# A change to a kernel

A Trainium2 kernel in raw Bass. Each change is traced through the code before it is run; then its result is given, and at the end why.

## The inputs

From the reference program:

~~~python
D_MODEL = 1024
BATCH = 1
SEQ = 512
DEPTH = 2
CHUNK = 64
Q_BLOCK = 128
A_HEADS = 8
A_HEAD_DIM = 64
A_WIDTH = A_HEADS * A_HEAD_DIM
IDX_HEADS = 8
IDX_DIM = 64
TOPK_MAX = 256
B_HEADS = 8
B_Q_LORA = 384
B_KV_LORA = 256
B_NOPE = 64
B_ROPE = 32
B_QK = B_NOPE + B_ROPE
B_V = 64
B_WIDTH = B_HEADS * B_V
ROPE_BASE = 10000.0
REL_BUCKETS = 32
REL_MAX_DIST = 128
D_FF = 2816
CONV_W = 3
EPS = 1e-6
IN_SIZES = (A_WIDTH, A_WIDTH, A_WIDTH,
            IDX_HEADS * IDX_DIM, IDX_DIM, IDX_HEADS,
            B_Q_LORA, B_KV_LORA, B_ROPE,
            D_MODEL, D_MODEL)
IN_COLS = 3 * A_WIDTH + IDX_HEADS * IDX_DIM + IDX_DIM + IDX_HEADS + B_Q_LORA + B_KV_LORA + B_ROPE + 2 * D_MODEL
DEPTH_2 = 1
HEAD_DIM = 64
DIL_PATTERNS = ((128, 1), (512, 4), (2048, 16))
DIL_BLOCK = 128
B_KV_HEADS = 2
B_GROUP = B_HEADS // B_KV_HEADS
CMP_LEN = 32
CMP_STRIDE = 16
CMP_HIDDEN = 128
SEL_BLOCK = 64
SEL_TOPN = 16
SEL_Q_CHUNK = 64
CMP_OVERLAP = (1.0, 2.0, 2.0, 2.0, 1.0)
WIN_LEN = 512
def setup_inputs(seed=0):
    out = dict(first_inputs(seed))
    for name, value in second_inputs(seed + 1).items():
        if name != "x":
            out[name + "_2"] = value
    return out
def setup_inputs(seed=0):
    import zlib
    import numpy as np
    out = dict(_drawn_inputs(seed))
    spreads = {}
    factors = {'rel_bias': 4.186,
     'norm_mix': 2.941,
     'a_q_norm': 8.0,
     'a_k_norm': 8.0,
     'b_cq_norm': 8.0,
     'b_ckv_norm': 8.0,
     'b_q_norm': 8.0,
     'b_k_norm': 8.0,
     'b_gate': 8.0,
     'conv_b': 4.359,
     'norm1_g_2': 8.0,
     'rel_bias_2': 5.532,
     'cmp_k_b1_2': 23.528,
     'cmp_v_b1_2': 64.0,
     'norm2_g_2': 4.819,
     'norm_f_g_2': 7.439}
    for name, (base, spread) in spreads.items():
        noise = np.random.default_rng([zlib.crc32(name.encode()), seed]).standard_normal(out[name].shape)
        drawn = base * np.exp(spread * noise) if base else spread * noise
        out[name] = jnp.asarray(drawn.astype(out[name].dtype))
    for name, factor in factors.items():
        out[name] = (out[name] * factor).astype(out[name].dtype)
    return out
~~~

## The kernel

This version passes the check below. Parts that the changes do not touch are left out, as marked.

~~~python
from contextlib import ExitStack
import numpy as np
import concourse.bass as bass
from concourse import mybir
F32 = mybir.dt.float32
F32R = mybir.dt.float32r
ALU = mybir.AluOpType
ACT = mybir.ActivationFunctionType
P = 128
S = 512
D = 1024
DC = D // P
LAYERS = 2
HEADS = 8
HD = 64
# ... lines 16 to 18 left out
QK, ROPE = 96, 32
FF = 2816
FC = FF // P
QB = S // P
NCMP = S // 16 - 1
EPS = 1e-6
GELU_C = (2 / np.pi) ** 0.5
NSMALL = 3
XPARTS = 4
BIG = 1e30
TAKEN, CLOSED = -3e38, -2e38
WT = 8
# ... lines 31 to 33 left out
ARENA = 54
WIN = 2 * P * 2 + P
PC_MIX = 0
# ... lines 37 to 66 left out
C_N = C_EPS + 1
W1_BLOCKS = dict(qi=32, misc=8, ki=8, cq=24, ckv=16, qa=32, ka=32, va=32, uqr=6, uqn=12, kn=8, fill=6, vb=8, merge=192,
                 out=64, up=352, down=176, pad=16)
W1_TILES = sum(W1_BLOCKS.values()) // WT
# ... lines 71 to 93 left out
    for n, key in enumerate(BESIDE_INDEX):
# ... lines 95 to 105 left out
    for part, (first, n) in enumerate(HALVES):
# ... lines 107 to 118 left out
    for part, (first, n) in enumerate(HALVES):
# ... lines 120 to 134 left out
NORMS_START = [("mix", DC)]
NORMS_1 = [("ffn", DC), ("next", DC)]
NORMS_2 = [("n2", DC), ("nf", DC)]
class Section:
# ... lines 139 to 142 left out
        count = {"v": 0, "a": 0}
        for n, (key, eng) in enumerate(tiles):
# ... lines 145 to 148 left out
        self.count = count
        self.norm_index = {k: n for n, (k, _) in enumerate(norms)}
        self.norms = len(norms)
        self.turns = len(items)
        self.pairs = len(items) // 2
        self.groups = len([0 for n in range(self.pairs) if closes(items[2 * n])])
        self.tile_done = sem(name + "tile_done")
        self.taken = {"v": sem(name + "tile_taken_v"), "a": sem(name + "tile_taken_a")}
        self.square_ready = sem(name + "square_ready")
        self.square_added = sem(name + "square_added")
        self.square_used = sem(name + "square_used")
        self.root_ready = sem(name + "root_ready")
        self.corrected = sem(name + "corrected")
# ... lines 162 to 171 left out
    def wait_done(self, eng, L, key):
        eng.wait_ge(self.tile_done, L * self.tiles + self.index[key] + 1)
    def wait_taken(self, eng, L, key):
        who, c = self.release[self.index[key]]
        eng.wait_ge(self.taken[who], L * self.count[who] + c)
# ... lines 177 to 183 stand in the diff
    with ExitStack() as ctx:
        def sb(name, shape, dt=F32):
            return ctx.enter_context(nc.sbuf_tensor(name, shape, dt))
        def sem(name):
            return ctx.enter_context(nc.semaphore(name))
# ... lines 189 to 193 left out
        cst = sb("cst", [P, C_N])
        p1 = sb("p1", [P, P1_N])
        p2 = sb("p2", [P, P2_N])
        pos = sb("pos", [P, 2, 16, 2], F32R)
        sq = sb("sq", [P, 3, S])
        rstd = sb("rstd", [P, S])
        rows_lo = sb("rows_lo", [P, S], F32R)
        spread_r = sb("spread_r", [P, 4 * P], F32R)
        newton = sb("newton", [P, S])
        work = sb("work", [P, 6, S])
        small = sb("small", [P, 128])
        tab = sb("tab", [32, 3 * HEADS])
        ident_r = sb("ident_r", [P, P], F32R)
        with nc.sbuf_tensor("arena", [P, ARENA, S], F32) as arena:
            pass
        arena_r = sb("arena_r", [P, ARENA, S], F32R)
        psum = [ctx.enter_context(nc.psum_tensor(f"out_tile{i}", [P, S], F32)) for i in range(4)]
        turn = [ctx.enter_context(nc.psum_tensor(f"turned{i}", [P, S], F32)) for i in range(2)]
        stat = [ctx.enter_context(nc.psum_tensor(f"stat{i}", [P, S], F32)) for i in range(2)]
        def chunks(first, n):
            return arena[:, first:first + n, :]
        def parts(hi, lo, step=1):
            def at(k, cols=slice(0, S), rows=slice(0, P)):
                return arena_r[rows, hi(k) if callable(hi) else hi + k * step, cols], \
                    arena_r[rows, lo(k) if callable(lo) else lo + k * step, cols]
            return at
        qa, ka, va, vb = chunks(0, 4), chunks(4, 4), chunks(8, 4), chunks(12, 4)
        h_mix = parts(16, 24)
        qn, qr, kn, kr = chunks(16, 4), chunks(20, 2), chunks(22, 4), chunks(26, 2)
        turned1 = chunks(28, 2 * SLOTS)
        qi, ki = chunks(32, 4), chunks(36, 1)
        misc, kr_all = chunks(37, 1), chunks(38, 1)
        rows_hi = arena_r[:, 39, :]
        cq, ckv = parts(40, 43), parts(46, 48)
# ... lines 228 to 231 left out
        mix_rstd = chunks(53, 1)
        y_a = parts(4, 0)
        y_b = parts(22, 16)
        h_ffn = parts(32, 40)
        merged = parts(lambda k: 8 + k, lambda k: 20 + k if k < 2 else 24 + k)
        hid = (0, 12)
        aq, ak, av, bq = chunks(0, 4), chunks(4, 4), chunks(8, 4), chunks(12, 4)
        kc, vc = parts(32, 34), parts(36, 38)
        gelu = parts(40, 42)
        k_cmp, v_cmp = chunks(44, 1), chunks(45, 1)
        gates = arena[:, 46, 0:QB * 24].rearrange("p (b n) -> p b n", n=24)
        ksl, kw, v2 = chunks(47, 2), chunks(49, 2), chunks(51, 2)
        turned2 = chunks(16, 2 * SLOTS)
# ... lines 245 to 252 stand in the diff
        cos, sin = cols(cst, C_COS, S), cols(cst, C_SIN, S)
        eps = cols(cst, C_EPS)
# ... lines 255 to 257 left out
        START = Section(sem, "start_", 1, [], NORMS_START, [])
        A = Section(sem, "one_", LAYERS, plan_first(), NORMS_1, ITEMS_1)
        B = Section(sem, "two_", 1, plan_second(), NORMS_2, ITEMS_2)
        landed = [sem(f"weights_landed{i}") for i in range(RING)]
        weights_begun = sem("weights_begun")
        load_x = [sem(f"load_x{i}") for i in range(XPARTS)]
        load_cst = sem("load_cst")
        load_p1 = sem("load_p1")
        load_p2 = sem("load_p2")
        load_small = sem("load_small")
        rows_done = sem("rows_done")
        rows_ready = sem("rows_ready")
        rows_kept = sem("rows_kept")
# ... lines 271 to 287 left out
        normed_hi = sem("normed_hi")
        h_ready = sem("h_ready")
# ... lines 290 to 293 left out
        hid_done = sem("hid_done")
# ... lines 295 to 306 left out
        def plain(eng):
            eng.sem_inc(waited, 1)
        @block.sync
        def _(sp):
            total = LAYERS * W1_TILES + W2_TILES
# ... lines 312 to 317 stand in the diff
                for s in range(RING):
                    sp.wait_ge(weights_split, i * RING + (s - RING + 1))
                    sp.dma_start(ring[:, s, :], stream[i * RING + s]).then_inc(landed[s], 16)
            for s in range(RING):
                sp.wait_ge(landed[s], 16 * (total // RING))
            for c in range(DC):
                sp.wait_ge(out_ready, c + 1)
                sp.dma_start(out_t[:, c, :], arena[:, c, :]).then_inc(out_done, 16)
            sp.wait_ge(out_done, 16 * DC)
        @block.tensor
        def _(pe):
            state = {"block": 0, "begin": False}
            def matmul(out, lhs, rhs, start, stop, **kw):
                for n, (l, r) in enumerate(((lhs[1], rhs[0]), (lhs[0], rhs[1]), (lhs[0], rhs[0]))):
                    ins = pe.matmul(out, l, r, start=start and n == 0, stop=stop and n == 2, **kw)
                    if state["begin"]:
                        ins.then_inc(weights_begun, 1)
                        state["begin"] = False
                return ins
            def stage(sec, L, tiles, base):
                def weight(i=None, per=0, wide=1):
                    b = state["block"]
                    state["block"] += wide
                    n, at = b // WT, slice(b % WT * P, (b % WT + wide) * P)
                    if b % WT == 0:
                        value = L * tiles + (base + n + 1)
                        if i is not None:
                            value = value + i * per
                        pe.wait_ge(weights_split, value)
                        state["begin"] = True
                    return w_hi[:, n % SPLIT, at], w_lo[:, n % SPLIT, at]
                def bank(key):
                    n = sec.tile_no(key)
                    if n >= 4:
                        eng, c = sec.release[n - 4]
                        pe.wait_ge(sec.taken[eng], L * sec.count[eng] + c)
                    return psum[n % 4]
                def linear(key, rhs, nk, m=P, ready=None, signal=h_ready):
                    ps = bank(key)
                    for k in range(nk):
                        w = weight()
                        if ready is not None:
# ... lines 360 to 365 stand in the diff
                            beside[k]()
                        w = weight(wide=4)
                        for b in range(QB):
                            ps = bank((name, b)) if k == 0 else psum[sec.tile_no((name, b)) % 4]
                            ins = matmul(ps[:, 0:width], lhs(k, slice(b * P, (b + 1) * P)), [part[:, 0:width] for part in w], start=(k == 0),
                                         stop=(k == nk - 1))
                            if k == nk - 1:
# ... lines 373 to 381 stand in the diff
                    for k in range(n):
# ... lines 383 to 412 left out
                def row_sums():
                    return latent_sums, head_sums, rope_sums, spread_rows
                def attention(score, values, turned, keys):
                    items, group = sec.items, 0
                    for i in range(sec.pairs + LAG_PV):
# ... lines 418 to 431 left out
                        if i >= LAG_PV:
# ... lines 433 to 439 left out
                            for k in range(nk):
                                for e in range(2):
                                    ins = pe.matmul(stat[group % 2][e * HD:(e + 1) * HD, b * P:(b + 1) * P],
                                                    values(pair[e], k),
                                                    turned[0:width, 2 * (m % SLOTS) + e, k * P:(k + 1) * P],
                                                    start=(opens(pair[0]) and k == 0),
                                                    stop=(closes(pair[0]) and k == nk - 1), skip_group_check=True)
# ... lines 447 to 474 stand in the diff
                A.wait_taken(pe, L, ("misc",))
                plain(pe)
                for b in range(QB):
                    ins = pe.transpose(ps[:, b * 32:(b + 1) * 32], misc[0:32, 0, b * P:(b + 1) * P], ident[0:32, 0:32])
                ins.then_inc(A.tile_done, 1)
                A.wait_taken(pe, L, ("ki",))
# ... lines 481 to 535 left out
                def score1(banks, pair):
# ... lines 537 to 560 left out
                    for e in range(2):
                        pe.matmul(banks[e][:, keys], ident_r[:, :], sel_r[:, b - 1, keys], start=False, stop=True)\
                          .then_inc(A.tile_done, 1)
# ... lines 564 to 567 left out
                pe.wait_ge(A.pv_taken, L * A.groups + A.groups)
                plain(pe)
# ... lines 570 to 597 stand in the diff
                    state["begin"] = False
                    pe.nop().then_inc(weights_begun, 1)
                pe.wait_ge(A.taken["a"], L * A.count["a"] + A.count["a"])
                pe.wait_ge(A.taken["v"], L * A.count["v"] + A.count["v"])
# ... lines 602 to 612 stand in the diff
                ps = bank(key)
                B.wait_taken(pe, 0, last)
                for k in range(16):
                    w = weight()
                    at = 2 * k % 16 * 32 + 2 * k // 16
# ... lines 618 to 672 left out
            pe.wait_ge(B.pv_taken, B.groups)
            plain(pe)
            linear_and_norm(lambda j: ("out", j), y_2, DC, "n2")
            for part, (first, n) in enumerate(HALVES):
                n0 = B.tile_no(("gate", first))
# ... lines 678 to 711 stand in the diff
                row = P * (WIN - 1)
                src = bass.AP(tensor=scratch.tensor, offset=t * HEADS * row + P - 1,
                              ap=[[WIN - 2, P], [row, HEADS], [1, S]])
                act.dma_start(dst[:, :, :], src).then_inc(signal, 16)
# ... lines 716 to 730 left out
            def row_root_of(L, norm, rows=P):
                n = ROW_NORMS.index(norm)
                act.wait_ge(row_used, L * len(SQUARES) + SQUARE_AT[dict(lat=("ckv", 1), qk=("ka", 3), b=("kn", 3))[norm]] + 1)
# ... lines 734 to 738 left out
                act.activation(newton[0:rows, :], rstd[0:rows, :], ACT.Square).then_inc(row_root, 1)
# ... lines 740 to 746 stand in the diff
                items = sec.items
                for n in range(len(items) + 2 * LAG_TURN):
# ... lines 749 to 754 left out
                    if n >= 2 * LAG_TURN:
# ... lines 756 to 760 left out
                        rows, w = (NCMP, P) if kind == "cmp" else (P, (b + 1) * P)
                        act.activation(turned[0:rows, m % (2 * SLOTS), 0:w], turn[m % 2][0:rows, 0:w], ACT.Copy)\
                           .then_inc(sec.turn_taken, 1)
            for k in range(DC):
# ... lines 765 to 775 stand in the diff
                    A.wait_done(act, L, key)
                    take(A, L, key, dst, rows)
# ... lines 778 to 782 left out
                    take_tile(("qi", c), qi[:, c, :])
                take_tile(("misc",), misc[0:96, 0, :], 96)
                take_tile(("ki",), ki[:, 0, :])
# ... lines 786 to 833 left out
                    n0 = A.tile_no(("up", 2 * first))
# ... lines 835 to 888 left out
        def _(dve):
            def took(ins, sec):
                ins.then_inc(sec.taken["v"], 1)
            def tile(sec, L, key):
                sec.wait_done(dve, L, key)
                return psum[sec.tile_no(key) % 4]
            def split(src, dst):
# ... lines 896 to 915 stand in the diff
                plain(dve)
                dve.scalar_tensor_tensor(out=t, in0=stat[ROW_STAT[norm]][0:rows, :], scalar=EPS, in1=t,
# ... lines 918 to 933 left out
                   .then_inc(spread_taken, 1)
# ... lines 935 to 941 stand in the diff
            def residual(sec, L, key, name=None):
                for j in range(DC):
# ... lines 944 to 962 stand in the diff
                    if i < sec.pairs:
                        for n in (2 * i, 2 * i + 1):
                            ps = tile(sec, L, ("score",) + items[n])
# ... lines 966 to 971 left out
                    if 1 <= i <= sec.pairs:
# ... lines 973 to 987 left out
                        dve.tensor_scalar(part, part, column, scale, ALU.mult,
                                          ALU.bypass if scale is None else ALU.mult).then_inc(sec.prob_odd, 1)
                    if i >= LAG_PV and closes(items[2 * (i - LAG_PV)]):
                        m = i - LAG_PV
                        kind, h, _ = items[2 * m]
                        dve.wait_ge(sec.pv_done, L * sec.pairs + m + 1)
                        split(stat[group % 2][:, :], target(kind, h // 2)).then_inc(sec.pv_taken, 1)
# ... lines 995 to 1009 stand in the diff
                    dve.tensor_scalar(p1[:, c:c + 1], p1[:, c:c + 1], factor, None, ALU.mult)
            dve.drain()
            dve.wait_ge(load_cst, 16)
# ... lines 1013 to 1024 stand in the diff
            dve.drain()
# ... lines 1026 to 1028 left out
            with dve.Fori(0, LAYERS) as L:
# ... lines 1030 to 1113 left out
                    kind, h, b = item
                    return maskb[:, (QB - 1 - b) * P:S] if kind == "b" else strips[:, h, (QB - 1 - b) * P:S]
# ... lines 1116 to 1122 stand in the diff
                                           ALU.mult), A)
                    A.wait_taken(dve, L, ("gb", j))
                    took(dve.tensor_tensor(work[:, 5, :], tile(A, L, ("pb", j))[:, :], work[:, 2 * (j % 2) + 1, :],
                                           ALU.mult), A)
# ... lines 1127 to 1134 left out
                for part, (first, n) in enumerate(HALVES):
                    n0 = A.tile_no(("up", 2 * first))
                    with dve.Fori(0, n // 2) as i:
# ... lines 1138 to 1155 left out
                                gated(0)
                        dve.drain()
# ... lines 1158 to 1166 stand in the diff
            for name, buf in (("kc", kc), ("vc", vc)):
                for g in range(2):
                    ps = tile(B, 0, (name, g))
                    places = []
                    for part in buf(g):
                        part = part.rearrange("p (r n) -> p r n", n=32)
# ... lines 1173 to 1208 left out
                took(dve.tensor_scalar(aq[:, c, :], tile(B, 0, ("aq", c))[:, :], -HD ** -0.5, None, ALU.mult), B)
            for c in range(4):
                took(dve.tensor_copy(ak[:, c, :], tile(B, 0, ("ak", c))[:, :]), B)
            for b in range(QB):
                took(dve.tensor_copy(av[:, b, :], tile(B, 0, ("av", b))[:, :]), B)
            for c in range(4):
                took(dve.tensor_scalar(bq[:, c, :], tile(B, 0, ("bq", c))[:, :], -HD ** -0.5, None, ALU.mult), B)
# ... lines 1216 to 1233 left out
            for part, (first, n) in enumerate(HALVES):
                n0 = B.tile_no(("gate", first))
                a0 = B.release[n0][1] - 1
                with dve.Fori(0, n // 2) as i:
                    for s in (1, 3):
                        dve.wait_ge(B.tile_done, i * 4 + (n0 + s + 1))
                        dve.wait_ge(B.taken["a"], i * 2 + (a0 + s // 2 + 1))
                        t = work[:, s - 1:s, :]
                        took(dve.tensor_tensor(t, psum[(n0 + s) % 4][:, :].unsqueeze(1), t, ALU.mult), B)
                        dve.drain()
# ... lines 1244 to 1253 stand in the diff
            def split_tile(number, s, arrived, reused):
# ... lines 1255 to 1327 left out
    nf = np.maximum(n, 1).astype(np.float32)
# ... lines 1329 to 1335 left out
def _constants():
# ... lines 1337 to 1359 left out
    dist = S - 1 - np.arange(WIN)
# ... lines 1361 to 1370 stand in the diff
    for g in range(0, P, 32):
# ... lines 1372 to 1378 left out
def _blocks(w, order="col", width=P):
    k = w.shape[0] // P
    n = -(-w.shape[1] // width)
    out = np.zeros((n, k, P, P), w.dtype)
    for j in range(n):
        part = w[:, j * width:(j + 1) * width]
        out[j, :, :, :part.shape[1]] = part.reshape(k, P, part.shape[1])
# ... lines 1386 to 1399 stand in the diff
def _columns(v):
    return v.reshape(-1, P).T
def _stream(a):
    parts = []
    for l in range(LAYERS):
        z = a["w_in"][l]
        sizes = (512, 512, 512, 512, 64, 8, QL, KVL, ROPE, D, D)
# ... lines 1407 to 1422 stand in the diff
    aq, ak, av, bq, kc, vc, ksl, vsl, kw, vw, gl = np.split(z, np.cumsum(sizes)[:-1], axis=1)
# ... lines 1424 to 1433 stand in the diff
    assert b.shape[0] == WT * (LAYERS * W1_TILES + W2_TILES)
# ... lines 1435 to 1444 left out
        for gain, plain, turned in ((a["b_q_norm"][l], PC_BQ, PC_BQR), (a["b_k_norm"][l], PC_BK, PC_BKR)):
# ... lines 1446 to 1456 left out
def kernel(**inputs):
# ... lines 1458 to 1460 left out
    par1, par2 = _parameters(a)
    consts, rows32, rows8 = _constants()
# ... lines 1463 to 1474 left out
    nc = bacc.Bacc("TRN2", target_bir_lowering=False, num_devices=1)
# ... lines 1476 to 1482 stand in the diff
    return np.ascontiguousarray(got.transpose(2, 1, 0)).reshape(1, S, D)
~~~

## The check

Each version is built for the chip and then run in the instruction-level simulator with its race detector on. The run must end, and the outputs must be finite and agree with the reference within bounds. A version can fail by a data race, a semaphore race, a deadlock, NaN or inf, wrong values, a read of memory that it has not written, or a refusal by the build. The simulator fills memory that was never written with NaN and refuses most reads of bytes that still belong to an earlier tile.

## Change 1, to the kernel above

~~~diff
--- before.py
+++ after.py
@@ -177,7 +177,9 @@
     def wait_summed(self, eng, L, name):
         eng.wait_ge(self.square_used, L * self.norms + self.norm_index[name] + 1)
     def wait_added(self, eng, L, name, k):
-        eng.wait_ge(self.square_added, L * self.norms * (DC - 1) + (self.norm_index[name] * (DC - 1) + k))
+        eng.wait_ge(self.square_added, L * self.norms * (DC - 2) + (self.norm_index[name] * (DC - 2) + k))
+    def wait_square(self, eng, L, name, k):
+        eng.wait_ge(self.square_ready, L * self.norms * DC + (self.norm_index[name] * DC + k + 1))
 def cols(ap, first, n=1):
     return ap[:, first:first + n]
 def two_blocks_kernel(nc, x_t, stream, par1, par2, consts, rows32, rows8, tables, spread, out_t, rows, scratch):
@@ -245,8 +247,10 @@
         strips_b = chunks(32, 8)
         y_2 = parts(4, lambda k: k if k < 4 else 8 + k)
         onehot = arena[0:32, 44:47, :].rearrange("p a b -> p (a b)")
-        rowmask = arena[0:HEADS, 47:51, :].rearrange("p a b -> p (a b)")
-        biasrow = arena[0:HEADS, 0:4, :].rearrange("p a b -> p (a b)")
+        rowmask = arena[0:2 * HEADS, 47:50, :].rearrange("p a b -> p (a b)")
+        biasrow = arena[0:2 * HEADS, 0:3, :].rearrange("p a b -> p (a b)")
+        bias_parts = ((stat[1], 0, HEADS, 0, 0, S), (psum[2], 0, 2 * HEADS, HEADS, WIN, S),
+                      (psum[3], 0, HEADS, 0, S, WIN - S), (psum[3], WIN - S, 2 * HEADS, HEADS, WIN + S, WIN - S))
         ident = cols(cst, C_ID, P)
         ones = cols(cst, C_ONE, P)
         perm = cols(cst, C_PERM, P)
@@ -312,6 +316,7 @@
             for i in range(XPARTS):
                 part = slice(i * DC // XPARTS, (i + 1) * DC // XPARTS)
                 sp.dma_start(x[:, part, :], x_t[:, part, :]).then_inc(load_x[i], 16)
+            sp.dma_start(cst[:, :], consts).then_inc(load_cst, 16)
             for s in range(RING):
                 sp.dma_start(ring[:, s, :], stream[s]).then_inc(landed[s], 16)
             with sp.Fori(1, total // RING) as i:
@@ -360,6 +365,16 @@
                             pe.wait_ge(signal, ready + (k + 1))
                         ins = matmul(ps[0:m, :], (w[0][:, 0:m], w[1][:, 0:m]), rhs(k), start=(k == 0), stop=(k == nk - 1))
                     ins.then_inc(sec.tile_done, 1)
+                def linear_pair(keys, rhs, nk, ready=None, signal=h_ready):
+                    banks = [bank(key) for key in keys]
+                    for k in range(nk):
+                        for ps in banks:
+                            w = weight()
+                            if ready is not None and ps is banks[0]:
+                                pe.wait_ge(signal, ready + (k + 1))
+                            ins = matmul(ps[:, :], w, rhs(k), start=(k == 0), stop=(k == nk - 1))
+                            if k == nk - 1:
+                                ins.then_inc(sec.tile_done, 1)
                 def token_major(name, lhs, nk, width=S, beside=None):
                     for k in range(nk):
                         if beside is not None and k in beside:
@@ -373,9 +388,13 @@
                                 ins.then_inc(sec.tile_done, 1)
                 def norm_sum(name):
                     m = sec.norm_index[name]
-                    sec.wait_added(pe, L, name, DC - 1)
+                    sec.wait_added(pe, L, name, DC - 2)
                     plain(pe)
-                    pe.matmul(stat[m % 2][:, :], ones, newton[:, :], start=True, stop=True).then_inc(sec.square_used, 1)
+                    pe.matmul(stat[m % 2][:, :], ones, newton[:, :], start=True, stop=False)
+                    sec.wait_square(pe, L, name, DC - 1)
+                    plain(pe)
+                    pe.matmul(stat[m % 2][:, :], ones, sq[:, (DC - 1) % 3, :], start=False, stop=True)\
+                      .then_inc(sec.square_used, 1)
                 def row_wait(key):
                     pe.wait_ge(row_square, L * len(SQUARES) + SQUARE_AT[key] + 1)
                 def latent_sums(name, n, g):
@@ -447,28 +466,27 @@
                             ins.then_inc(sec.pv_done, 1)
                             group += closes(pair[0])
                 def linear_and_norm(key, rhs, nk, name, ready=None, signal=None):
-                    for j in range(DC):
-                        linear(key(j), rhs, nk, ready=ready if j == 0 else None, signal=signal)
-                    norm_sum(name)
-                return weight, bank, linear, token_major, norm_sum, attention, linear_and_norm, row_sums()
-            pe.wait_ge(load_small, 16 * NSMALL)
-            for t in range(3):
-                for c, width in enumerate((S, WIN - S)):
-                    n = 2 * t + c
-                    if n >= 4:
-                        pe.wait_ge(rows_ready, n - 3)
-                    at = (t > 0) * WIN + c * S
-                    pe.matmul(psum[n % 4][0:HEADS, 0:width], tab[:, t * HEADS:(t + 1) * HEADS],
-                              onehot[:, at:at + width], start=True, stop=True).then_inc(rows_done, 1)
-            pe.wait_ge(rows_ready, 6)
+                    linear_pair((key(0), key(1)), rhs, nk, ready=ready, signal=signal)
+                    for j in range(2, DC):
+                        linear(key(j), rhs, nk)
+                    if name is not None:
+                        norm_sum(name)
+                return weight, bank, (linear, linear_pair), token_major, norm_sum, attention, linear_and_norm, row_sums()
             pe.wait_ge(load_cst, 16)
             stage(START, 0, 0, 0)[4]("mix")
+            pe.wait_ge(load_small, 16 * NSMALL)
+            for bank, to, rows_n, table, at, width in bias_parts:
+                pe.matmul(bank[0:rows_n, to:to + width], tab[:, table:table + rows_n], onehot[:, at:at + width],
+                          start=True, stop=True).then_inc(rows_done, 1)
             with pe.Fori(0, LAYERS) as L:
                 state["block"] = 0
-                weight, bank, linear, token_major, norm_sum, attention, linear_and_norm, sums = stage(A, L, W1_TILES, 0)
+                weight, bank, lines, token_major, norm_sum, attention, linear_and_norm, sums = stage(A, L, W1_TILES, 0)
+                linear, linear_pair = lines
                 latent_sums, head_sums, rope_sums, spread_rows = sums
-                for c in range(4):
-                    linear(("qi", c), h_mix, DC, ready=L * 3 * DC if c == 0 else None)
+                linear_pair((("qi", 0), ("qi", 1)), h_mix, DC, ready=L * 3 * DC)
+                pe.wait_ge(rows_ready, len(bias_parts))
+                for c in range(2, 4):
+                    linear(("qi", c), h_mix, DC)
                 linear(("misc",), h_mix, DC, m=96)
                 linear(("ki",), h_mix, DC)
                 ps = bank(("wi",))
@@ -570,28 +588,30 @@
                 for j in range(DC):
                     linear(("pa", j), y_a, 4)
                     linear(("pb", j), y_b, 4)
-                    linear(("ga", j), h_ffn, DC, ready=L * 3 * DC + DC if j == 0 else None)
-                    linear(("gb", j), h_ffn, DC)
+                    if j == 0:
+                        linear_pair((("ga", j), ("gb", j)), h_ffn, DC, ready=L * 3 * DC + DC)
+                    else:
+                        linear(("ga", j), h_ffn, DC)
+                        linear(("gb", j), h_ffn, DC)
                 linear_and_norm(lambda j: ("out", j), merged, DC, "ffn", L * DC, merged_done)
                 for part, (first, n) in enumerate(HALVES):
                     n0 = A.tile_no(("up", 2 * first))
                     v0, at = A.release[n0][1], state["block"]
                     with pe.Fori(0, n // 2) as i:
-                        for s in range(4):
-                            pe.wait_ge(A.taken["v"], L * A.count["v"] + i * 4 + (v0 + s - 4))
+                        for s in (0, 2):
+                            pe.wait_ge(A.taken["v"], L * A.count["v"] + i * 4 + (v0 + s - 3))
                             for k in range(DC):
-                                w = weight(i, 4)
-                                if part == 0 and s == 0:
-                                    pe.wait_ge(h_ready, L * 3 * DC + (2 * DC + k + 1))
-                                ins = matmul(psum[(n0 + s) % 4][:, :], w, h_ffn(k), start=(k == 0), stop=(k == DC - 1))
-                            ins.then_inc(A.tile_done, 1)
+                                for e in range(2):
+                                    w = weight(i, 4)
+                                    if part == 0 and s == 0 and e == 0:
+                                        pe.wait_ge(h_ready, L * 3 * DC + (2 * DC + k + 1))
+                                    ins = matmul(psum[(n0 + s + e) % 4][:, :], w, h_ffn(k), start=(k == 0),
+                                                 stop=(k == DC - 1))
+                                    if k == DC - 1:
+                                        ins.then_inc(A.tile_done, 1)
                     state["block"] = at + 2 * n * DC
-                    if part == 0:
-                        for j in range(DC):
-                            linear(("down", part, j), parts(*hid), n, ready=L * FC + first if j == 0 else None,
-                                   signal=hid_done)
-                    else:
-                        linear_and_norm(lambda j: ("down", 1, j), parts(*hid), n, "next", L * FC + first, hid_done)
+                    linear_and_norm(lambda j: ("down", part, j), parts(*hid), n, "next" if part == 1 else None,
+                                    L * FC + first, hid_done)
                 A.wait_done(pe, L, ("down", 1, DC - 1))
                 for _ in range(W1_BLOCKS["pad"] // WT):
                     weight(wide=WT)
@@ -602,11 +622,11 @@
                 pe.wait_ge(A.corrected, L * A.norms + A.norms)
                 pe.wait_ge(A.turn_taken, L * A.turns + A.turns)
             state["block"] = 0
-            weight, bank, linear, token_major, norm_sum, attention, linear_and_norm, _ = stage(B, 0, 0, LAYERS * W1_TILES)
-            for name in ("kc", "vc"):
-                for g in range(2):
-                    first = name == "kc" and g == 0
-                    linear((name, g), h_mix, DC, ready=LAYERS * 3 * DC if first else None)
+            weight, bank, lines, token_major, norm_sum, attention, linear_and_norm, _ = stage(B, 0, 0, LAYERS * W1_TILES)
+            linear, linear_pair = lines
+            linear_pair((("kc", 0), ("kc", 1)), h_mix, DC, ready=LAYERS * 3 * DC)
+            for g in range(2):
+                linear(("vc", g), h_mix, DC)
             def both(src, at):
                 return [arena_r[:, first:first + 2, at:at + 32] for first in src]
             for key, src, last in ((("hk",), (32, 34), ("kc", 1)), (("hv",), (36, 38), ("vc", 1))):
@@ -678,34 +698,31 @@
                 v0, a0, at = B.release[n0 + 1][1] - 1, B.release[n0][1] - 1, state["block"]
                 pe.wait_ge(B.taken["v"], v0)
                 with pe.Fori(0, n // 2) as i:
-                    for s in range(4):
-                        eng, c = ("a", a0) if s % 2 == 0 else ("v", v0)
-                        pe.wait_ge(B.taken[eng], i * 2 + (c + s // 2 - 1))
+                    for s in (0, 2):
+                        pe.wait_ge(B.taken["a"], i * 2 + (a0 + s // 2 - 1))
+                        pe.wait_ge(B.taken["v"], i * 2 + (v0 + s // 2 - 1))
                         for k in range(DC):
-                            w = weight(i, 4)
-                            if part == 0 and s == 0:
-                                pe.wait_ge(h_ready, LAYERS * 3 * DC + DC + k + 1)
-                            ins = matmul(psum[(n0 + s) % 4][:, :], w, h_ffn(k), start=(k == 0), stop=(k == DC - 1))
-                        ins.then_inc(B.tile_done, 1)
+                            for e in range(2):
+                                w = weight(i, 4)
+                                if part == 0 and s == 0 and e == 0:
+                                    pe.wait_ge(h_ready, LAYERS * 3 * DC + DC + k + 1)
+                                ins = matmul(psum[(n0 + s + e) % 4][:, :], w, h_ffn(k), start=(k == 0),
+                                             stop=(k == DC - 1))
+                                if k == DC - 1:
+                                    ins.then_inc(B.tile_done, 1)
                 state["block"] = at + 2 * n * DC
-                if part == 0:
-                    for j in range(DC):
-                        linear(("down", part, j), parts(*hid), n, ready=LAYERS * FC + first if j == 0 else None,
-                               signal=hid_done)
-                else:
-                    linear_and_norm(lambda j: ("down", 1, j), parts(*hid), n, "nf", LAYERS * FC + first, hid_done)
+                linear_and_norm(lambda j: ("down", part, j), parts(*hid), n, "nf" if part == 1 else None,
+                                LAYERS * FC + first, hid_done)
         @block.scalar
         def _(act):
-            for dst, src in ((onehot[:, 0:2 * WIN], rows32), (tab[:, :], tables), (rowmask[:, 0:3 * WIN], rows8)):
+            for dst, src in ((onehot[:, 0:2 * WIN], rows32), (tab[:, :], tables), (rowmask[:, 0:2 * WIN], rows8)):
                 act.dma_start(dst, src).then_inc(load_small, 16)
-            act.dma_start(cst[:, :], consts).then_inc(load_cst, 16)
+            act.dma_start(p1[:, :], par1).then_inc(load_p1, 16)
             act.dma_start(spread_in, spread).then_inc(load_spread, 16)
-            act.dma_start(p1[:, :], par1).then_inc(load_p1, 16)
             act.dma_start(p2[:, :], par2).then_inc(load_p2, 16)
-            act.wait_ge(load_cst, 16)
             def repeat_rows(t):
                 act.dma_start(scratch[t].rearrange("h (r m) -> r h m", r=P),
-                              rows[:, t * WIN:t * WIN + WIN - 1].unsqueeze(0).to_broadcast([P, HEADS, WIN - 1]))\
+                              rows[t * HEADS:(t + 1) * HEADS, 0:WIN - 1].unsqueeze(0).to_broadcast([P, HEADS, WIN - 1]))\
                    .then_inc(rows_out, 16)
             def load_strips(dst, t, signal):
                 act.wait_ge(rows_out, 16 * (t + 1))
@@ -740,7 +757,7 @@
             def norm_upper(base, dst):
                 for k in range(DC):
                     act.wait_ge(normed, base + (k + 1))
-                    act.activation(dst(k)[0], work[:, k % 3, :], ACT.Copy).then_inc(normed_hi, 1)
+                    act.activation(dst(k)[0], turn[k % 2][:, :], ACT.Copy).then_inc(normed_hi, 1)
             def take(sec, L, key, dst, rows=P):
                 act.activation(dst, psum[sec.tile_no(key) % 4][0:rows, :], ACT.Copy).then_inc(sec.taken["a"], 1)
             def attention(sec, L, turned, width):
@@ -765,11 +782,13 @@
                 if k % (DC // XPARTS) == 0:
                     act.wait_ge(load_x[k // (DC // XPARTS)], 16)
                 square(START, 0, "mix", k, x[:, k, :])
+            act.wait_ge(load_cst, 16)
             root(START, 0, "mix", D)
             norm_upper(0, h_mix)
-            act.wait_ge(rows_ready, 6)
-            act.dma_start(rows, biasrow[:, 0:3 * WIN]).then_inc(rows_kept, 16)
-            act.wait_ge(rows_kept, 16)
+            act.wait_ge(rows_ready, len(bias_parts))
+            act.dma_start(rows[0:HEADS, :], biasrow[0:HEADS, 0:WIN]).then_inc(rows_kept, 16)
+            act.dma_start(rows[HEADS:3 * HEADS, :], biasrow[:, WIN:2 * WIN]).then_inc(rows_kept, 16)
+            act.wait_ge(rows_kept, 32)
             repeat_rows(0)
             with act.Fori(0, LAYERS) as L:
                 def take_tile(key, dst, rows=P):
@@ -896,20 +915,18 @@
                 dve.tensor_copy(dst[0], src)
                 dve.drain()
                 return dve.tensor_tensor(dst[1], src, dst[0].bitcast(F32), ALU.subtract)
-            def inverse_root(sec, L, name, dim, dst=None):
+            def inverse_root(sec, L, name, dim):
                 m = sec.norm_index[name]
-                estimate, t = rstd[:, :], newton[:, :]
-                dst = estimate if dst is None else dst
+                ps = stat[m % 2][:, :]
                 dve.wait_ge(sec.root_ready, L * sec.norms + m + 1)
                 plain(dve)
-                dve.scalar_tensor_tensor(out=t, in0=stat[m % 2][:, :], scalar=dim * EPS, in1=t,
-                                         op0=ALU.add, op1=ALU.mult)
-                dve.drain()
-                dve.tensor_scalar(t, t, -0.5 / dim, 1.5, ALU.mult, ALU.add)
-                dve.drain()
-                dve.tensor_tensor(dst, estimate, t, ALU.mult).then_inc(sec.corrected, 1)
-                dve.drain()
-                return dst
+                dve.scalar_tensor_tensor(out=ps, in0=ps, scalar=dim * EPS, in1=newton[:, :], op0=ALU.add, op1=ALU.mult)
+                dve.drain()
+                dve.tensor_scalar(ps, ps, -0.5 / dim, 1.5, ALU.mult, ALU.add)
+                dve.drain()
+                dve.tensor_tensor(ps, ps, rstd[:, :], ALU.mult).then_inc(sec.corrected, 1)
+                dve.drain()
+                return ps
             def row_inverse_root(L, norm, rows=P):
                 t, upper, lower = newton[0:rows, :], rows_hi[0:rows, :], rows_lo[0:rows, :]
                 dve.wait_ge(row_root, L * len(ROW_NORMS) + ROW_NORMS.index(norm) + 1)
@@ -935,7 +952,7 @@
             def add_square(sec, L, name, k):
                 if k < 1:
                     return
-                dve.wait_ge(sec.square_ready, L * sec.norms * DC + (sec.norm_index[name] * DC + k + 1))
+                sec.wait_square(dve, L, name, k)
                 dve.tensor_tensor(newton[:, :], sq[:, 0, :] if k == 1 else newton[:, :], sq[:, k % 3, :], ALU.add)\
                    .then_inc(sec.square_added, 1)
                 dve.drain()
@@ -944,19 +961,19 @@
                     took(dve.tensor_tensor(x[:, j, :], tile(sec, L, key(j))[:, :], x[:, j, :], ALU.add), sec)
                     if name:
                         add_square(sec, L, name, j - 1)
-                if name:
-                    add_square(sec, L, name, DC - 1)
-            def norm_input(base, gain, scale, dst):
+            def norm_input(base, gain, scale, dst, keep=None):
                 for k in range(DC + 1):
                     if k < DC:
-                        if k >= 3:
+                        if k >= 2:
                             dve.drain()
-                        dve.scalar_tensor_tensor(out=work[:, k % 3, :], in0=x[:, k, :], scalar=gain(k), in1=scale,
+                        dve.scalar_tensor_tensor(out=turn[k % 2][:, :], in0=x[:, k, :], scalar=gain(k), in1=scale,
                                                  op0=ALU.mult, op1=ALU.mult).then_inc(normed, 1)
+                    elif keep is not None:
+                        dve.tensor_copy(keep, scale)
                     if k >= 1:
                         hi, lo = dst(k - 1)
                         dve.wait_ge(normed_hi, base + k)
-                        dve.tensor_tensor(lo, work[:, (k - 1) % 3, :], hi.bitcast(F32), ALU.subtract).then_inc(h_ready, 1)
+                        dve.tensor_tensor(lo, turn[(k - 1) % 2][:, :], hi.bitcast(F32), ALU.subtract).then_inc(h_ready, 1)
             def attention(sec, L, bias, width, gate, target):
                 items, group = sec.items, 0
                 for i in range(sec.pairs + LAG_PV):
@@ -995,15 +1012,16 @@
                         group += 1
             def p1col(L, c, rows=P):
                 return p1[0:rows, bass.ds(L * PC_N + c, 1)]
-            dve.wait_ge(load_small, 16 * NSMALL)
-            for t in range(3):
-                for c, w in enumerate((S, WIN - S)):
-                    n = 2 * t + c
-                    at = t * WIN + c * S
-                    dve.wait_ge(rows_done, n + 1)
-                    dve.scalar_tensor_tensor(out=biasrow[:, at:at + w], in0=psum[n % 4][0:HEADS, 0:w], scalar=-1.0,
-                                             in1=rowmask[:, at:at + w], op0=ALU.mult, op1=ALU.add).then_inc(rows_ready, 1)
+            for k in range(DC - 1):
+                add_square(START, 0, "mix", k)
             dve.wait_ge(load_p1, 16)
+            scale = inverse_root(START, 0, "mix", D)
+            norm_input(0, lambda k: cols(p1, PC_MIX + k), scale, h_mix, mix_rstd[:, 0, :])
+            dve.wait_ge(rows_done, len(bias_parts))
+            for bank, to, rows_n, table, at, width in bias_parts:
+                dve.scalar_tensor_tensor(out=biasrow[0:rows_n, at:at + width], in0=bank[0:rows_n, to:to + width], scalar=-1.0,
+                                         in1=rowmask[0:rows_n, at:at + width], op0=ALU.mult, op1=ALU.add)\
+                   .then_inc(rows_ready, 1)
             for l in range(LAYERS):
                 for c, factor in ((PC_AQ, -HD ** -0.5), (PC_BQ, -QK ** -0.5), (PC_BQR, -QK ** -0.5)):
                     c += l * PC_N
@@ -1013,12 +1031,6 @@
             dve.tensor_copy(ident_r[:, :], ident)
             dve.wait_ge(load_spread, 16)
             dve.tensor_copy(spread_r[:, :], spread_in)
-            for i in range(XPARTS):
-                dve.wait_ge(load_x[i], 16)
-            for k in range(DC):
-                add_square(START, 0, "mix", k)
-            inverse_root(START, 0, "mix", D, dst=mix_rstd[:, 0, :])
-            norm_input(0, lambda k: cols(p1, PC_MIX + k), mix_rstd[:, 0, :], h_mix)
             dve.wait_ge(load_p2, 16)
             for twice in range(2):
                 dve.tensor_copy(pos[:, 0, :, twice], p2[:, P2_POS:P2_POS + 16])
@@ -1116,7 +1128,9 @@
                 dve.wait_ge(strips_ready, L * 3 + 3)
                 attention(A, L, bias1, lambda item: (item[2] + 1) * P, lambda item: None,
                           lambda kind, c: (y_a if kind == "a" else y_b)(c))
-                norm_input(L * 3 * DC + DC, lambda k: p1col(L, PC_MIX + k), mix_rstd[:, 0, :], h_ffn)
+                dve.tensor_copy(stat[0][:, :], mix_rstd[:, 0, :])
+                dve.drain()
+                norm_input(L * 3 * DC + DC, lambda k: p1col(L, PC_MIX + k), stat[0][:, :], h_ffn)
                 for j in range(DC):
                     A.wait_taken(dve, L, ("ga", j))
                     took(dve.tensor_tensor(work[:, 4, :], tile(A, L, ("pa", j))[:, :], work[:, 2 * (j % 2), :],
@@ -1158,9 +1172,8 @@
                         gated(1)
                     residual(A, L, lambda j: ("down", part, j), "next" if part == 1 else None)
                 dve.drain()
-                inverse_root(A, L, "next", D, dst=mix_rstd[:, 0, :])
                 norm_input(L * 3 * DC + 3 * DC, lambda k: p1[:, bass.ds(L * PC_N + (PC_N + PC_MIX + k), 1)],
-                           mix_rstd[:, 0, :], h_mix)
+                           inverse_root(A, L, "next", D), h_mix, mix_rstd[:, 0, :])
             for e in range(2):
                 for part in gelu(e):
                     dve.memset(part.bitcast(F32), 0.0)
@@ -1244,10 +1257,10 @@
                         split(t, [arena_r[:, bass.ds(i * 2 + (h + s // 2), 1), :] for h in hid]).then_inc(hid_done, 1)
                 residual(B, 0, lambda j: ("down", part, j), "nf" if part == 1 else None)
             dve.drain()
-            inverse_root(B, 0, "nf", D)
+            last = inverse_root(B, 0, "nf", D)
             for k in range(DC):
                 dve.scalar_tensor_tensor(out=arena[:, k, :], in0=x[:, k, :], scalar=cols(p2, P2_NF + k),
-                                         in1=rstd[:, :], op0=ALU.mult, op1=ALU.mult)\
+                                         in1=last, op0=ALU.mult, op1=ALU.mult)\
                    .then_inc(out_ready, 1)
         @block.gpsimd
         def _(pool):
@@ -1361,10 +1374,10 @@
     onehot = np.zeros((32, 2 * WIN), np.float32)
     onehot[_bucket_one(-dist), np.arange(WIN)] = 1
     onehot[_bucket_two(np.maximum(dist, 0)), WIN + np.arange(WIN)] = 1
-    mask = np.zeros((HEADS, 3 * WIN), np.float32)
+    mask = np.zeros((2 * HEADS, 2 * WIN), np.float32)
     times = (dist <= 128).astype(int) + (dist % 4 == 0) + (dist % 16 == 0)
-    mask[:, WIN:2 * WIN] = np.where((dist >= 0) & (times > 0), -np.log(np.maximum(times, 1)), BIG)
-    mask[:, 2 * WIN:] = np.where(dist >= 0, 0, BIG)
+    mask[:HEADS, WIN:] = np.where((dist >= 0) & (times > 0), -np.log(np.maximum(times, 1)), BIG)
+    mask[HEADS:, WIN:] = np.where(dist >= 0, 0, BIG)
     return c, onehot, mask
 def _spreads():
     t = np.zeros((P, 4 * P), np.float32)
@@ -1386,14 +1399,22 @@
     if order == "row":
         out = out.transpose(1, 0, 2, 3)
     return out.reshape(n * k, P, P)
-def _interleave(*parts):
-    return np.concatenate([p.reshape(DC, -1, P, P) for p in parts], axis=1).reshape(-1, P, P)
+def _paired(blocks, k):
+    first = blocks[:2 * k].reshape(2, k, P, P).transpose(1, 0, 2, 3).reshape(-1, P, P)
+    return np.concatenate([first, blocks[2 * k:]])
+def _merge(pa, pb, ga, gb):
+    out = []
+    for j in range(DC):
+        pa_j, pb_j, ga_j, gb_j = (b.reshape(DC, -1, P, P)[j] for b in (pa, pb, ga, gb))
+        gates = np.concatenate([ga_j, gb_j])
+        out += [pa_j, pb_j, _paired(gates, DC) if j == 0 else gates]
+    return np.concatenate(out)
 def _ffn(first, second, down):
     out = []
     for at, n in HALVES:
         c = slice(at * P, (at + n) * P)
-        pair = [_blocks(w[:, c]).reshape(n, -1, P, P) for w in (first, second)]
-        out += [np.concatenate(pair, axis=1).reshape(-1, P, P), _blocks(down[c])]
+        pair = [_blocks(w[:, c]).reshape(n, DC, 1, P, P) for w in (first, second)]
+        out += [np.concatenate(pair, axis=2).reshape(-1, P, P), _paired(_blocks(down[c]), n)]
     return out
 def _twice(w):
     return np.concatenate([w, w], axis=1)
@@ -1407,16 +1428,16 @@
         qa, ka, va, qi, ki, wi, cq, ckv, kr, ga, gb = np.split(z, np.cumsum(sizes)[:-1], axis=1)
         mixed = np.zeros((D, P), z.dtype)
         mixed[:, 0:8], mixed[:, 64:96] = wi, kr
-        parts += [_blocks(qi), _blocks(mixed), _blocks(_twice(ki)), _blocks(cq), _blocks(ckv), _blocks(qa), _blocks(ka),
+        parts += [_paired(_blocks(qi), DC), _blocks(mixed), _blocks(_twice(ki)), _blocks(cq), _blocks(ckv), _blocks(qa), _blocks(ka),
                   _blocks(va, "row")]
         uq = a["b_w_uq"][l].reshape(QL, HEADS, QK)
         parts += [_blocks(uq[:, :, HD:].reshape(QL, -1)), _blocks(uq[:, :, :HD].reshape(QL, -1))]
         ukv = a["b_w_ukv"][l].reshape(KVL, HEADS, 2, HD)
         parts += [_blocks(ukv[:, :, 0].reshape(KVL, -1)), np.zeros((W1_BLOCKS["fill"], P, P), z.dtype),
                   _blocks(ukv[:, :, 1].reshape(KVL, -1), "row")]
-        parts += [_interleave(_blocks(a["w_proj_a"][l]), _blocks(a["w_proj_b"][l]), _blocks(ga), _blocks(gb))]
+        parts += [_merge(_blocks(a["w_proj_a"][l]), _blocks(a["w_proj_b"][l]), _blocks(ga), _blocks(gb))]
         up = a["w_up"][l]
-        parts += [_blocks(a["w_out"][l])] + _ffn(up[:, :FF], up[:, FF:], a["w_down"][l])
+        parts += [_paired(_blocks(a["w_out"][l]), DC)] + _ffn(up[:, :FF], up[:, FF:], a["w_down"][l])
         parts += [np.zeros((W1_BLOCKS["pad"], P, P), z.dtype)]
     z = a["w_in_2"][0]
     sizes = (512, 512, 512, 512, 128, 128, 128, 128, 128, 128, 24)
@@ -1424,10 +1445,10 @@
     def groups(w):
         return np.concatenate([_blocks(_twice(w[:, g * HD:(g + 1) * HD])) for g in range(2)])
     w2k, w2v = a["cmp_k_w2_2"][0], a["cmp_v_w2_2"][0]
-    parts += [groups(kc), groups(vc), a["cmp_k_w1_2"][0].reshape(16, P, P), a["cmp_v_w1_2"][0].reshape(16, P, P)]
+    parts += [_paired(groups(kc), DC), groups(vc), a["cmp_k_w1_2"][0].reshape(16, P, P), a["cmp_v_w1_2"][0].reshape(16, P, P)]
     parts += [_twice(w2k)[None], _twice(w2v)[None], np.zeros((W2_BLOCKS["padw"], P, P), z.dtype)]
     parts += [groups(ksl), groups(kw), _blocks(np.concatenate([vsl, vw, gl, np.zeros((D, P), z.dtype)], axis=1), "row")]
-    parts += [_blocks(aq), _blocks(ak), _blocks(av, "row"), _blocks(bq), _blocks(a["w_out_2"][0])]
+    parts += [_blocks(aq), _blocks(ak), _blocks(av, "row"), _blocks(bq), _paired(_blocks(a["w_out_2"][0]), DC)]
     parts += _ffn(a["w_gate_2"][0], a["w_up_2"][0], a["w_down_2"][0])
     parts += [np.zeros((W2_BLOCKS["pad"], P, P), z.dtype)]
     b = np.concatenate(parts)
@@ -1476,7 +1497,7 @@
     args = [nc.dram_tensor(k, v.shape, F32, kind="ExternalInput").ap() for k, v in arrays.items()]
     out = nc.dram_tensor("out_t", (P, DC, S), F32, kind="ExternalOutput").ap()
     scratch = nc.dram_tensor("bias_rows", (3, HEADS, P * (WIN - 1)), F32, kind="Internal").ap()
-    rows = nc.dram_tensor("bias_kept", (HEADS, 3 * WIN), F32, kind="Internal").ap()
+    rows = nc.dram_tensor("bias_kept", (3 * HEADS, WIN), F32, kind="Internal").ap()
     two_blocks_kernel(nc, *args, out, rows, scratch)
     r = run_bass_kernel_spmd(nc, [arrays], core_ids=[0])
     got = r.results[0]["out_t"]
~~~

### Trace

1. Hunks in order.
 - Section: `wait_added` counts DC-2 adds per norm; new `wait_square`.
 - Names: `rowmask` on arena 47-49, 16 rows; `biasrow` on 0-2; `bias_parts` on stat[1], psum[2], psum[3].
 - sync: the `cst` load moves here.
 - tensor: `linear_pair`; a two-matmul `norm_sum`; bias matmuls after the START norm; pairs for qi, ga/gb, out, up, down and kc.
 - scalar: loads reordered; `norm_upper` reads turn[k%2]; `rows` is stored by two DMAs.
 - vector: `inverse_root` works in place in stat[m%2]; `norm_input` uses turn[0..1] and an optional `keep`; START norm precedes the bias rows; stat[0] is refilled from `mix_rstd`.
 - host: mask, `_paired`, `_merge`, `_ffn`, DRAM `rows` shape.

2. Square counts. `residual` calls `add_square` with j-1, so k = 0..6, and k < 1 returns. That gives 6 increments = DC-2. For A at L=1, norm "next", `wait_added(..., 6)` waits for 1·2·6 + 6 + 6 = 24, the total of two layers. START calls `range(DC - 1)`, also 6. Square 7 sits in sq slot 7%3 = 1. The PE waits square_ready ≥ idx·8+8 and adds it with `start=False, stop=True` on the bank opened by `start=True`, so the bits are set and it accumulates. All eight squares are summed once.

3. Can slot 1 be overwritten while the PE reads it? Within the norm, 7 is the last square. The bodies of `square` and `root` are left out. `square_used` now hangs on the second matmul, so any wait on it covers both the `newton` read and the sq read. The root can only be right after it.

4. START on vector: the `load_x` waits are gone. ACT waits `load_x[k // 2]` before each square, and DVE passes `root_ready`, which follows the finished sum of all eight squares. The x reads are therefore ordered through ACT and PE. `load_p1` is awaited before the gain columns are read. The later p1 scaling touches AQ, BQ and BQR columns, not MIX. ACT waits `load_cst` before `root`, which needs eps; PE waits it before `ones`.

5. Bias shapes. WIN = 640. The parts are: stat[1] rows 0-7, cols 0-511; psum[2] 16 rows, at 640, width 512; psum[3] cols 0-127, 8 rows, at 512; psum[3] cols 128-255, 16 rows, at 1152. `tab[:, 8:24]` has 16 columns, tables 1 and 2. The last at+width is 1280, within 3·512 = 1536. Does the second `start=True` in psum[3] destroy the first result? The Trainium skill's PSUM page says it clears bits, not data, and neither group accumulates afterwards. DVE reads only after `rows_done` reaches 4, so no bank is shared in time.

6. Bias data. The host mask is (16, 1280), with table 1 in rows 0-7 and table 2 in rows 8-15 of the right half. The first half is zero, for table 0. ACT stores `biasrow[0:8, 0:640]` to rows 0-7 and `biasrow[:, 640:1280]` to rows 8-23. `repeat_rows(t)` reads rows 8t..8t+7, columns 0..638. Rows 8-15 of the left half of biasrow are never written and never read. `rows_kept` is awaited at 32, the full count of both DMAs. `rowmask` is read after `rows_done`, whose producer waited for `load_small`.

7. Bias against the layer. The PE issues the bias matmuls before the loop, and qi 0 and 1 use psum[0] and psum[1]. `pe.wait_ge(rows_ready, len(bias_parts))` stands before qi 2 and 3, which use psum[2] and psum[3]. DVE reaches the bias rows after `norm_input`, which needs only ACT; ACT waits `rows_ready` only after `norm_upper`. No cycle.

8. Is the spread input still intact when it is copied after `norm_input`? The definition of `spread_in` is left out, so its address cannot be compared with chunks 16-31 and 53. No printed line shows an overlap.

9. `norm_input` with two banks. k=0: DVE writes turn[0]. k=1: it writes turn[1], waits normed_hi base+1, reads turn[0]. k=2: drain, then it writes turn[0]; ACT's read of it was awaited at k=1. k=7: it writes turn[1], whose ACT read (k=5) was awaited at k=6. k=8: copy to `keep`, wait base+8, read turn[1]. While DVE writes one bank, ACT reads the other. The same-engine read of turn[k-1] is covered by the DVE→ACT→DVE semaphore path, even at k=1 and k=8 where no drain stands.

10. Are turn[0..1] free then? At h_ffn DVE has passed `pv_done` for all pairs; those products consume `turned`, which ACT filled from turn. At "next" and START no transposes run. The next attention's transposes need probabilities that DVE and GpSimd make later.

11. stat as scale. It stays live through `norm_input`. START and "ffn" use stat[0], "next" uses stat[1]. The PE's next writers of stat (row sums, attention, next norm) stand behind matmuls waiting for the eighth `h_ready`. That increment sits on the last subtraction, after the k=7 product and the `keep` copy on the strict FIFO vector queue. The refill `dve.tensor_copy(stat[0][:, :], mix_rstd[:, 0, :])` comes after every PV group was read; the PE's next stat[0] write is the "ffn" sum, behind ga(0). The copy is followed by a drain.

12. Operand legality. The page allows one PSUM tensor input per VectorE instruction and 4-byte writes. `inverse_root`: ps with newton, ps alone, ps with rstd. `norm_input`: x with stat, then turn with hi. Final: x with `last`. Each has one PSUM tensor at most, and PSUM outputs are fp32.

13. Do the unprinted "ffn" and "n2" calls still read `rstd`, now only the estimate? Those lines are left out. The old function already returned `dst`, although the printed old calls ignored it, which is consistent with those callers using the return; nothing printed contradicts it.

14. `linear_pair` banks. For out 0 and 1 it waits for pa7 and pb7 taken, whose inputs ga7 and gb7 are finished. For ga0 and gb0 it waits for tiles before pa0. For qi and kc, n < 4. `tile_done` is raised for each bank in key order. No wait needs the pair itself.

15. Up loop A. Tile n0+s+1 needs count v0+s+1-4 = v0+s-3, the new wait. At i+1, s=0 it asks for v0+1+4i, tiles 4i and 4i+1 of the half, both computed. B: a0-1, v0-1, then a0, v0, the same four thresholds as before, grouped.

16. Stream order. `_paired` turns [2,k] into [k,2], as `for k: for ps in banks` consumes. `_ffn` gives (n, DC, 2), consumed as s, k, e. For down, k = n and the first 2n blocks are paired. `_merge` keeps pa, pb, ga, gb per j and pairs only j=0. Block totals do not change; each loop trip still uses 32 blocks = 4 tiles, matching `weight(i, 4)`.

17. Stage returns. Index 4 is still `norm_sum`, and `lines` is unpacked in both blocks. `name=None` skips the norm for part 0.

18. Weighing. No printed line yields a fault. The riskiest new access is the long-lived stat[m%2] scale beside PE writes, closed by the eighth `h_ready`. What remains open is the unseen `spread_in` placement and two unseen callers. The forecast is a pass.

Verdict before the run: it passes the check (chance of passing: 82 in 100).

### Result

The version passed the check. It also gave the right result on a Trainium2 chip.

## Why change 1 passed

A near version failed with a data race:

~~~text
PsumBankConflict: PSUM bank conflict (core 0): DVE READ(out_tile3) and the earlier PE WRITE(out_tile3) both use PSUM bank 3, partitions 0-31, and nothing orders them: the earlier instruction is PE instruction #6 and engine DVE is only synchronized with PE instructions through #5.
Prior Instruction I-140 :  PE Matmult out=[dt.float32@out_tile3_set+128:[[512, 16], [1, 128]]] in=[dt.float32@arena_set+23680:[[27648, 32], [1, 128]], dt.float32@tab_set+8:[[24, 32], [1, 16]]] start_tensor_calc=True stop_tensor_calc=True tile_size=(32, 32) tile_position=(0, 0)  update:S[rows_done]++1
[cut]
~~~

From that version to this one:

~~~diff
--- before.py
+++ after.py
@@ -1018,6 +1018,6 @@
             scale = inverse_root(START, 0, "mix", D)
             norm_input(0, lambda k: cols(p1, PC_MIX + k), scale, h_mix, mix_rstd[:, 0, :])
-            for n, (bank, to, rows_n, table, at, width) in enumerate(bias_parts):
-                dve.wait_ge(rows_done, n + 1)
+            dve.wait_ge(rows_done, len(bias_parts))
+            for bank, to, rows_n, table, at, width in bias_parts:
                 dve.scalar_tensor_tensor(out=biasrow[0:rows_n, at:at + width], in0=bank[0:rows_n, to:to + width], scalar=-1.0,
                                          in1=rowmask[0:rows_n, at:at + width], op0=ALU.mult, op1=ALU.add)\
~~~

`bias_parts` puts two results in one PSUM bank: `(psum[3], 0, HEADS, ...)` and `(psum[3], WIN - S, 2 * HEADS, ...)`, columns 0-127 and 128-255. The columns are disjoint, but the partitions share quadrant 0-31, so a DVE read of the first and a PE write of the second conflict by bank. The PSUM page states the rule per bank × quadrant, and the message applies it to bank 3, partitions 0-31.

The line that keeps it right is `dve.wait_ge(rows_done, len(bias_parts))`. It waits for all four bias matmuls before any of the four reads. The near version waited `rows_done, n + 1` inside the loop. At n = 2 it had only 3, so DVE could read `psum[3][0:8, 0:128]` while the fourth matmul wrote `out_tile3` from column 128 over 16 rows.

The message fits exactly: the PE write is at `out_tile3_set+128`, 16 partitions by 128 columns. It is PE instruction #6 (two norm matmuls, then four bias matmuls) and DVE is synchronized only through #5, the third bias matmul.

The other new bank sharing holds too: `norm_input` waits `normed_hi` before `turn[k % 2]` is reused, and the START scale lies in stat[0], while the bias matmul writes stat[1].

The trace in hindsight. The forecast was right. Step 5 decided it: it found the two parts in psum[3] and closed the bank sharing with "DVE reads only after `rows_done` reaches 4".

Step 2 is false in "`residual` calls `add_square` with j-1, so k = 0..6": k runs -1..6; the six increments stand.

Step 11 is false in "The PE's next writers of stat ... stand behind matmuls waiting for the eighth `h_ready`": after START the next writer is the bias matmul into stat[1], which has no `h_ready` wait. It is safe because that scale is in stat[0].

Steps 3, 8 and 13 rested on left-out lines (`square` and `root`, `spread_in`, the unseen callers). The pass shows no failure there.

To carry over. When several small results are packed into one PSUM bank, check that the reader waits for the last matmul into that bank and quadrant, not only for the one whose columns it reads, unless the later matmuls wait for the reader.
